# A change to a kernel

A Trainium2 kernel in raw Bass. Each change is traced through the code before it is run; then its result is given, and at the end why.

## The inputs

From the reference program:

~~~python
D_MODEL = 1024
BATCH = 1
SEQ = 256
DEPTH = 1
DEC_BATCH = 1
DEC_SEQ = 1024
PAST_LEN = 128
N_ATTN_HEADS = 8
N_KV_HEADS = 2
ATTN_HEAD_DIM = 64
WINDOW = 128
ATTN_BLOCK = 128
ROPE_THETA = 10000.0
N_GLA_HEADS = 4
GLA_KEY_DIM = 64
GLA_VALUE_DIM = 128
GLA_GATE_RANK = 16
GLA_GATE_NORMALIZER = 16.0
GLA_CHUNK = 64
D_FF = 2816
EPS = 1e-6
ATTN_Q = N_ATTN_HEADS * ATTN_HEAD_DIM
ATTN_KV = N_KV_HEADS * ATTN_HEAD_DIM
GLA_QK = N_GLA_HEADS * GLA_KEY_DIM
GLA_V = N_GLA_HEADS * GLA_VALUE_DIM
MIX_WIDTH = ATTN_Q + GLA_V
IN_SPLIT_OFFSETS = [ATTN_Q, ATTN_Q + ATTN_KV, ATTN_Q + 2 * ATTN_KV, ATTN_Q + 2 * ATTN_KV + GLA_QK, ATTN_Q + 2 * ATTN_KV + 2 * GLA_QK, ATTN_Q + 2 * ATTN_KV + 2 * GLA_QK + GLA_V, ATTN_Q + 2 * ATTN_KV + 2 * GLA_QK + 2 * GLA_V, ATTN_Q + 2 * ATTN_KV + 2 * GLA_QK + 2 * GLA_V + GLA_GATE_RANK]
IN_PROJ_WIDTH = ATTN_Q + 2 * ATTN_KV + 2 * GLA_QK + 2 * GLA_V + 2 * GLA_GATE_RANK
kernel_name = 'hymba_swa_gla_macaron_encoder'
def setup_inputs(seed: int = 0) -> dict:
    key = jax.random.key(seed)
    ks = jax.random.split(key, 24)
    f32 = jnp.float32
    def w(k, shape, fan_in):
        return jax.random.normal(k, shape, f32) * (fan_in ** -0.5)
    def gain(k, shape):
        return 1.0 + 0.01 * jax.random.normal(k, shape, f32)
    return {
        'x_prompt': jax.random.normal(ks[0], (BATCH, SEQ, D_MODEL), f32),
        'x_sample': jax.random.normal(ks[1], (DEC_BATCH, DEC_SEQ, D_MODEL), f32),
        'norm_ffn1': gain(ks[2], (DEPTH, D_MODEL)),
        'w_ffn1_gate': w(ks[3], (DEPTH, D_MODEL, D_FF), D_MODEL),
        'w_ffn1_up': w(ks[4], (DEPTH, D_MODEL, D_FF), D_MODEL),
        'w_ffn1_down': w(ks[5], (DEPTH, D_FF, D_MODEL), D_FF),
        'norm_mix': gain(ks[6], (DEPTH, D_MODEL)),
        'w_in': w(ks[7], (DEPTH, D_MODEL, IN_PROJ_WIDTH), D_MODEL),
        'attn_sink': 0.5 * jax.random.normal(ks[8], (DEPTH, N_ATTN_HEADS), f32),
        'w_gla_decay_fwd': w(ks[9], (DEPTH, GLA_GATE_RANK, GLA_QK), GLA_GATE_RANK),
        'b_gla_decay_fwd': 0.1 * jax.random.normal(ks[10], (DEPTH, GLA_QK), f32),
        'w_gla_decay_bwd': w(ks[11], (DEPTH, GLA_GATE_RANK, GLA_QK), GLA_GATE_RANK),
        'b_gla_decay_bwd': 0.1 * jax.random.normal(ks[12], (DEPTH, GLA_QK), f32),
        'gla_out_norm': gain(ks[13], (DEPTH, GLA_VALUE_DIM)),
        'w_out': w(ks[14], (DEPTH, MIX_WIDTH, D_MODEL), MIX_WIDTH),
        'norm_ffn2': gain(ks[15], (DEPTH, D_MODEL)),
        'w_ffn2_gate': w(ks[16], (DEPTH, D_MODEL, D_FF), D_MODEL),
        'w_ffn2_up': w(ks[17], (DEPTH, D_MODEL, D_FF), D_MODEL),
        'w_ffn2_down': w(ks[18], (DEPTH, D_FF, D_MODEL), D_FF),
        'norm_final': gain(ks[19], (D_MODEL,)),
    }
def setup_inputs(seed=0):
    import zlib
    import numpy as np
    out = dict(_drawn_inputs(seed))
    spreads = {}
    factors = {'norm_ffn1': 8.0,
     'norm_mix': 6.739,
     'attn_sink': 8.0,
     'b_gla_decay_fwd': 4.622,
     'b_gla_decay_bwd': 4.784,
     'gla_out_norm': 8.0,
     'norm_ffn2': 8.0,
     'norm_final': 5.676}
    for name, (base, spread) in spreads.items():
        noise = np.random.default_rng([zlib.crc32(name.encode()), seed]).standard_normal(out[name].shape)
        drawn = base * np.exp(spread * noise) if base else spread * noise
        out[name] = __import__('jax').numpy.asarray(drawn.astype(out[name].dtype))
    for name, factor in factors.items():
        out[name] = (out[name] * factor).astype(out[name].dtype)
    return out
~~~

## The kernel

This version passes the check below. Parts that the changes do not touch are left out, as marked.

~~~python
from contextlib import ExitStack
import concourse.bass as bass
import numpy as np
from concourse import mybir
F32 = mybir.dt.float32
F32R = mybir.dt.float32r
BF16 = mybir.dt.bfloat16
ALU = mybir.AluOpType
ACT = mybir.ActivationFunctionType
AX = mybir.AxisListType
P = 128
D_MODEL = 1024
KT = D_MODEL // P
SEQS = (256, 1024)
TOK = sum(SEQS)
TT = TOK // P
D_FF = 2816
GROUPS = D_FF // (2 * P)
CHUNKS = ((0, 512), (512, 512), (1024, 256))
NCH = len(CHUNKS)
NORM_COLS = 256
NORM_STEPS = TOK // NORM_COLS
EPS = 1e-6
HEADS, KV, HD = 8, 2, 64
HPG = HEADS // KV
GLA_HEADS, DK, DV, RANK = 4, 64, 128, 16
GATE_NORM = 16.0
C = 64
SEQ_CHUNKS = tuple(s // C for s in SEQS)
ROW_AK = HEADS * HD
ROW_AV = ROW_AK + KV * HD
ROW_GQ = ROW_AV + KV * HD
ROW_GK = ROW_GQ + GLA_HEADS * DK
ROW_GV = ROW_GK + GLA_HEADS * DK
ROW_GG = ROW_GV + GLA_HEADS * DV
ROW_R = ROW_GG + GLA_HEADS * DV
IN_W = ROW_R + 2 * RANK
IN_TILES = IN_W // P
ROW_E = IN_TILES * P
RAW, SPLIT = 3, 3
U_IN = 6 * GROUPS
U_OUT = U_IN + 1 + IN_TILES
U_FFN2 = U_OUT + KT
U_END = U_FFN2 + 6 * GROUPS
NEG = -1e30
def build(nc, x_prompt, x_sample, norm_ffn1, w_ffn1_gate, w_ffn1_up, w_ffn1_down, norm_mix, w_in, attn_sink,
# ... lines 47 to 50 left out
    with ctx:
        def sb(name, shape, dt=F32, scope=ctx):
            return scope.enter_context(nc.sbuf_tensor(name, shape, dt))
        def sem(name):
            return ctx.enter_context(nc.semaphore(name))
# ... lines 56 to 61 left out
        ones = sb("ones", [P, P])
# ... lines 63 to 73 left out
        with ExitStack() as s:
            s.enter_context(nc.sbuf_tensor("under_stage", [P, 3, TOK], F32))
# ... lines 76 to 82 left out
        with ExitStack() as s:
            s.enter_context(nc.sbuf_tensor("under_o", [P, KT - 1, TOK], F32))
            masks = sb("masks", [P, 2, P], scope=s)
        with ExitStack() as s:
            gg = sb("gg", [P, GLA_HEADS, TOK], scope=s)
        with ExitStack() as s:
            x_in = [sb(f"x_in{t}", [P, D_MODEL], scope=s) for t in range(TT)]
        o_raw = sb("o_raw", [P, KT, TOK])
# ... lines 91 to 103 left out
            k_in = [sb(f"k_in{j}", [P, TOK], scope=s) for j in range(2)]
            k_out = [sb(f"k_out{j}", [P, TOK], scope=s) for j in range(2)]
            gk = sb("gk", [P, TOK], scope=s)
            gvT = sb("gvT", [P, TOK], scope=s)
            gla_vn = [sb(f"gla_vn{j}", [P, TT, DV], scope=s) for j in range(2)]
            gla_kn = sb("gla_kn", [P, TT, P], scope=s)
            gla_a = [sb(f"gla_a{j}", [P, TT, P], scope=s) for j in range(2)]
            gla_dec = sb("gla_dec", [P, DV, TOK // C], scope=s)
        with ExitStack() as s:
            gsq = [sb(f"gsq{j}", [P, TOK], scope=s) for j in range(2)]
        with ExitStack() as s:
            q_in1, q_sw1, probsT = sb("q_in1", [HD, HEADS, P], scope=s), sb("q_sw1", [HD, HEADS, P], scope=s), \
                sb("probsT", [P, 2, 3, P], scope=s)
            grs = sb("grs", [P, GLA_HEADS * TT], scope=s)
            q_in = [sb("q_in0", [HD, HEADS, P], scope=s), q_in1]
            q_sw = [sb("q_sw0", [HD, HEADS, P], scope=s), q_sw1]
            q_rot = [sb(f"q_rot{j}", [HD, HEADS, P], scope=s) for j in range(2)]
            kT = sb("kT", [HD, KV, TOK + 2 * P], scope=s)
            vN = sb("vN", [P, TT + 2, P], scope=s)
# ... lines 123 to 133 left out
        MX, NEGM, DSINK, SUM, ESINK, RDEN = range(6)
        ps = ctx.enter_context(nc.psum_tensor("ps", [P, 8, 512], F32))
        GU, DN = 0, 4
        O_BANKS = (2, 3, 7)
        SUMS = (2, 3, 2)
        psf = ps[:, :, :].rearrange("p b n -> p (b n)")
# ... lines 140 to 142 left out
        LO = RAW
        x_loaded = [sem(f"x_loaded{c}") for c in range(NCH)]
        x_turned, x_kept_act, x_kept_dve = sem("x_turned"), sem("x_kept_act"), sem("x_kept_dve")
        def named(prefix, names):
            return {k: sem(f"{prefix}_{k}") for k in names.split()}
        norm_names = "square sum mean sqrt rstd"
        N1, NM, N2 = (named(n, norm_names + " hi lo") for n in ("norm_ffn1", "norm_mix", "norm_ffn2"))
        NF = named("norm_final", norm_names)
        ffn_names = "gate_used gu_done gate_rs up_rs silu prod hid_hi hid_lo dn_done dn_added"
        A1, A2 = named("ffn1", ffn_names), named("ffn2", ffn_names)
        GU_FREE, DN_USED, DN_FREE = 2, 1, 4
        in_done, in_moved = sem("in_done"), sem("in_moved")
        IN_USED, IN_FREE = 2 * NCH, NCH
        GATE_FREE = NCH
        in_stored = [sem(f"in_stored{j}") for j in range(3)]
        o_hi, o_lo, out_done, out_added = (sem(n) for n in ("o_hi", "o_lo", "out_done", "out_added"))
        G = named("gla", "zeroed ones w_ld ld_tables gate z abs exp ln log scan eb enb diff es e_stored ld_k ld_v "
# ... lines 160 to 162 left out
        gn = named("gla_norm", "ld silu square sum mean sqrt rstd spread scaled gated")
        T = named("attn", "ld pads cosd sind keys vT vN window qcos qsin qrot s max negm dsink p es den rden turned "
                          "pT_act pT_dve pv o_nat oT o_kept")
        S_FREE, P_FREE, PT_FREE, ON_FREE, OT_FREE = 8, 4, 1, 2, 1
        t_ld = [sem(f"attn_ld{j}") for j in range(2)]
        y_scaled, y_turned, y_kept = sem("y_scaled"), sem("y_turned"), sem("y_kept")
        y_stored = [sem(f"y_stored{j}") for j in range(4)]
        N_CONST_LD = 7
        def col_unit(w, col, cols=P):
            return w[0].rearrange("(k p) n -> p k n", p=P)[:, :, bass.ds(col, cols)]
        def row_unit(w, row):
            return w[0][bass.ds(row, P), :].rearrange("p (k n) -> p k n", k=KT)
        def u_col(n):
            return (2 + 3 * (n % 2)) * 512 + n // 2 * DV
        first_chunks = (0, SEQ_CHUNKS[0])
        last_chunks = (SEQ_CHUNKS[0] - 1, TOK // C - 1)
        block = ctx.enter_context(nc.Block())
        @block.sync
        def _(sp):
            sp.dma_start(ident[:, :], c_ident).then_inc(ld_const, 16)
            def x_load(t):
                src = x_prompt[0][t * P:(t + 1) * P, :] if t < 2 else x_sample[0][(t - 2) * P:(t - 1) * P, :]
                sp.dma_start(x_in[t][:, :], src).then_inc(x_loaded[t // 4], 16)
# ... lines 186 to 192 left out
            def load_unit(unit, slot, src, cols=P):
                sp.wait_ge(w_lo_ready, unit + 1)
                sp.dma_start(w_raw[slot][:, :, 0:cols], src).then_inc(w_loaded[slot], 16)
            def ffn_units(base, wg, wu, wd, i):
                for j, src in enumerate((col_unit(wg, i * 2 * P), col_unit(wu, i * 2 * P),
                                         col_unit(wg, i * 2 * P + P), col_unit(wu, i * 2 * P + P),
                                         row_unit(wd, i * 2 * P), row_unit(wd, i * 2 * P + P))):
                    load_unit(base + j + 6 * i, j % RAW, src)
# ... lines 201 to 219 left out
            def load_q(h):
                for half in range(2):
                    sp.dma_start(gq[h % 3][half * DK:(half + 1) * DK, :],
                                 proj[h * DK + ROW_GQ:(h + 1) * DK + ROW_GQ, :]).then_inc(q_ld[h % 3], 16)
            def load_decays(h):
                for e, to in enumerate((e_fw, k_in, k_out)):
                    row = ROW_E + (3 * h + e) * P
                    sp.dma_start(to[h % 2][:, :], proj[row:row + P, :]).then_inc(e_ld[h % 2], 16)
            def load_k(h):
                for half in range(2):
                    sp.dma_start(gk[half * DK:(half + 1) * DK, :], proj[h * DK + ROW_GK:(h + 1) * DK + ROW_GK, :]
                                 ).then_inc(G["ld_k"], 16)
            def load_v(h):
                sp.dma_start(gvT[:, :], proj[h * DV + ROW_GV:(h + 1) * DV + ROW_GV, :]).then_inc(G["ld_v"], 16)
            load_k(0)
            load_decays(0)
# ... lines 236 to 257 left out
            for h in range(GLA_HEADS):
                sp.dma_start(gg[:, h, :], proj[ROW_GG + h * DV:ROW_GG + (h + 1) * DV, :]).then_inc(gn["ld"], 16)
            ak = proj[ROW_AK:ROW_AK + KV * HD, :].rearrange("(g d) n -> d g n", d=HD)
            aq = proj[0:HEADS * HD, :].rearrange("(h d) n -> d h n", d=HD)
            halves = [(slice(a * HD // 2, (a + 1) * HD // 2), slice((1 - a) * HD // 2, (2 - a) * HD // 2)) for a in range(2)]
            sp.dma_start(kT[:, :, P:P + TOK], ak).then_inc(T["ld"], 16)
            for to, of in halves:
                sp.dma_start(k_sw[to, :, :], ak[of, :, :]).then_inc(T["ld"], 16)
            sp.dma_start(vT[:, :], proj[ROW_AV:ROW_AV + KV * HD, :]).then_inc(T["ld"], 16)
            sp.dma_start(cos[:, :], c_cos).then_inc(T["ld"], 16)
            sp.dma_start(sin[:, :], c_sin).then_inc(T["ld"], 16)
            sp.dma_start(window_f[:, :, :, :], c_window).then_inc(T["ld"], 16)
            def q_loads(b, p):
                cols = bass.ds(b * P, P)
                sp.dma_start(q_in[p][:, :, :], aq[:, :, cols]).then_inc(t_ld[p], 16)
                for to, of in halves:
                    sp.dma_start(q_sw[p][to, :, :], aq[of, :, cols]).then_inc(t_ld[p], 16)
            q_loads(0, 0)
            sp.wait_ge(gn["sum"], GLA_HEADS)
            q_loads(1, 1)
            with sp.Fori(1, TT // 2) as i:
# ... lines 279 to 292 left out
        def _(pool):
            pool.sem_inc(w_lo_ready, LO)
            def split_lo(unit, slot):
                pool.wait_ge(w_hi_ready, unit + 1)
                nc.gpsimd.tensor_tensor(w_lo[slot][:, :, :], w_raw[slot][:, :, :], w_hi[slot][:, :, :].bitcast(F32),
                                        ALU.subtract).then_inc(w_lo_ready, 1)
# ... lines 299 to 301 left out
                    split_lo(3 * i + j, j)
            for u in range(early // 3 * 3, early):
                split_lo(u, u % 3)
            for h in range(GLA_HEADS):
                p = h % 2
                pool.wait_ge(e_ld[p], 48 * (h // 2 + 1))
                pool.wait_ge(G["ld_k"], 32 * (h + 1))
                nc.gpsimd.tensor_tensor(k_in[p][:, :], gk[:, :], k_in[p][:, :], ALU.mult).then_inc(G["ke"], 1)
                nc.gpsimd.tensor_tensor(k_out[p][:, :], gk[:, :], k_out[p][:, :], ALU.mult).then_inc(G["ks"], 1)
            pool.wait_ge(T["ld"], 7 * 16)
            with pool.Fori(0, TT // 2) as i:
                for p in range(2):
                    b = 2 * i + p
                    cols = bass.ds(b * P, P)
                    pool.wait_ge(t_ld[p], 48 * i + 48)
                    nc.gpsimd.tensor_tensor(q_in[p][:, :, :], q_in[p][:, :, :],
                                            cos[:, cols].unsqueeze(1).to_broadcast([HD, HEADS, P]),
                                            ALU.mult).then_inc(T["qcos"], 1)
                    nc.gpsimd.tensor_tensor(q_sw[p][:, :, :], q_sw[p][:, :, :],
                                            sin[:, cols].unsqueeze(1).to_broadcast([HD, HEADS, P]),
                                            ALU.mult).then_inc(T["qsin"], 1)
                    pool.wait_ge(T["qcos"], b + 1)
                    pool.wait_ge(T["qsin"], b + 1)
                    pool.wait_ge(T["s"], HPG * b - 2 * HPG + S_FREE + 4)
                    nc.gpsimd.tensor_tensor(q_rot[p][:, :, :], q_in[p][:, :, :], q_sw[p][:, :, :],
                                            ALU.add).then_inc(T["qrot"], 1)
            rest = U_END - early
            with pool.Fori(0, rest // 3) as i:
# ... lines 330 to 334 left out
        def _(act):
# ... lines 336 to 341 left out
            act.sem_inc(T["o_kept"], OT_FREE)
            def split_hi(unit, slot):
                uses = 16 * (unit // RAW + 1) if isinstance(unit, int) else unit
                act.wait_ge(w_loaded[slot], uses)
                nc.scalar.activation(w_hi[slot][:, :, :], w_raw[slot][:, :, :], ACT.Copy).then_inc(w_hi_ready, 1)
            def loads_of(base, per, i, j):
                return 16 * (base // RAW + j // RAW + 1) + 16 * (per // RAW) * i
            def gained_hi(N, gain, c, k):
                c0, n = CHUNKS[c]
                nc.scalar.activation(h_hi[:, k, c0:c0 + n], xT[:, k, c0:c0 + n], ACT.Copy,
                                     scale=gains[:, gain, k:k + 1]).then_inc(N["hi"], 1)
            def squares(N, c, k, idx, ring):
                c0, n = CHUNKS[c]
                if idx >= ring:
                    act.wait_ge(N["sum"], idx - ring + 1)
                nc.scalar.activation(square[idx % ring][:, 0:n], xT[:, k, c0:c0 + n], ACT.Square
                                     ).then_inc(N["square"], 1)
            def root(N, c):
                c0, n = CHUNKS[c]
                act.wait_ge(N["mean"], c + 1)
                nc.scalar.activation(rstd[:, c0:c0 + n], rstd[:, c0:c0 + n], ACT.Sqrt).then_inc(N["sqrt"], 1)
            def split_second(A, base):
                act.wait_ge(w_loaded[1], loads_of(base, 6, 0, 1))
                nc.scalar.activation(w_hi[1][:, :, :], w_raw[1][:, :, :], ACT.Copy).then_inc(w_hi_ready, 1)
            def ffn_body(A, base, i, first=False, last=False):
                def split(j):
                    act.wait_ge(w_loaded[j % RAW], loads_of(base, 6, i, j))
                    nc.scalar.activation(w_hi[j % SPLIT][:, :, :], w_raw[j % RAW][:, :, :],
                                         ACT.Copy).then_inc(w_hi_ready, 1)
# ... lines 371 to 374 left out
                for s in range(6):
# ... lines 376 to 379 left out
                    act.wait_ge(A["gate_rs"], 6 * i + s + 1)
                    nc.scalar.activation(silu[s % 2][:, 0:n], scaled_g[s % 2][:, 0:n], ACT.Silu).then_inc(A["silu"], 1)
                    act.wait_ge(A["prod"], 6 * i + s + 1)
                    nc.scalar.activation(hid_hi[:, t, c0:c0 + n], prod[s % 2][:, 0:n],
# ... lines 384 to 429 left out
            def split_ahead(i, j, w):
                act.wait_ge(in_done, IN_USED + NCH * w - NCH)
                act.wait_ge(w_loaded[(j + 1) % RAW], loads_of(U_IN, 3, i, j + 1))
                nc.scalar.activation(w_hi[(j + 1) % SPLIT][:, :, :], w_raw[(j + 1) % RAW][:, :, :],
                                     ACT.Copy).then_inc(w_hi_ready, 1)
            def store(j, w):
                act.wait_ge(in_moved, IN_FREE + NCH * w + NCH)
                act.dma_start(proj[bass.ds((w - 1) * P, P), :], stage[j][:, :]).then_inc(in_stored[j], 16)
            def load_decay(h):
                act.wait_ge(G["gate"], NCH * h + NCH)
                for half, (wd, bd) in enumerate(((w_gla_decay_fwd, b_gla_decay_fwd), (w_gla_decay_bwd, b_gla_decay_bwd))):
                    act.dma_start(w_dec[2 * RANK:2 * RANK + 1, half * DK:(half + 1) * DK],
                                  bd[:, bass.ds(h * DK, DK)]).then_inc(G["w_ld"], 16)
                    act.dma_start(w_dec[half * RANK:(half + 1) * RANK, half * DK:(half + 1) * DK],
                                  wd[0][:, bass.ds(h * DK, DK)]).then_inc(G["w_ld"], 16)
            def log_gate(h):
                act.wait_ge(G["e_stored"], 48 * h + 48)
                for c, (c0, n) in enumerate(CHUNKS):
                    act.wait_ge(G["gate"], NCH * h + NCH + c + 1)
                    nc.scalar.activation(gla_z[:, c0:c0 + n], ps[:, c, 0:n], ACT.Copy).then_inc(G["z"], 1)
                act.wait_ge(G["z"], GATE_FREE + NCH * h + NCH)
                nc.scalar.activation(gla_t[:, :], gla_z[:, :], ACT.Abs).then_inc(G["abs"], 1)
                act.wait_ge(G["abs"], h + 1)
                nc.scalar.activation(gla_t[:, :], gla_t[:, :], ACT.Exp, scale=-1.0).then_inc(G["exp"], 1)
                act.wait_ge(G["exp"], h + 1)
                nc.scalar.activation(gla_t[:, :], gla_t[:, :], ACT.Ln, bias=1.0).then_inc(G["ln"], 1)
            def decays(h):
                act.wait_ge(G["scan"], 2 * h + 2)
                nc.scalar.activation(gla_t[:, :], gla_b[:, :], ACT.Exp, scale=1.0 / GATE_NORM).then_inc(G["eb"], 1)
                act.wait_ge(G["diff"], 2 * h + 2)
                nc.scalar.activation(gla_z[:, :], gla_z[:, :], ACT.Exp, scale=1.0 / GATE_NORM).then_inc(G["es"], 1)
                act.wait_ge(G["eb"], h + 1)
                nc.scalar.activation(gla_b[:, :], gla_b[:, :], ACT.Exp, scale=-1.0 / GATE_NORM).then_inc(G["enb"], 1)
                act.wait_ge(G["enb"], h + 1)
                act.wait_ge(G["es"], h + 1)
                for e, decay in enumerate((gla_t, gla_b, gla_z)):
                    act.dma_start(proj[bass.ds(h * 3 * P + (ROW_E + e * P), P), :], decay[:, :]
                                  ).then_inc(G["e_stored"], 16)
# ... lines 468 to 485 left out
            def turned(h, name, done, to):
                for c, (c0, n) in enumerate(CHUNKS):
                    act.wait_ge(G[name], NCH * h + c + 1)
                    nc.scalar.copy(to[:, c0 // P:(c0 + n) // P, :],
                                   ps[:, 4 + c, 0:n].rearrange("p (t d) -> p t d", d=P)).then_inc(G[done], 1)
# ... lines 491 to 507 left out
            for h in range(GLA_HEADS):
# ... lines 509 to 511 left out
                for start, parity in ((0, 0), (1, 1)):
                    for a, b in zip(first_chunks, last_chunks):
                        n = len(range(a + start, b, 2))
                        col = u_col(a + start)
                        nc.scalar.copy(gla_s[h % 2][0:DK, :, a + start + 1:b + 1:2],
                                       psf[0:DK, col:col + n * DV].rearrange("p (n d) -> p d n", d=DV)
                                       ).then_inc(G["u_fw"], 1)
                if h + 1 < GLA_HEADS:
                    turned(h + 1, "vT", "vN", gla_vn[(h + 1) % 2])
                    turned(h + 1, "kT", "kN", gla_kn)
                    spread(h + 1)
                for c, (c0, n) in enumerate(CHUNKS):
                    act.wait_ge(G["o"], NCH * h + c + 1)
                    nc.scalar.copy(o_raw[:, 4 + h, c0:c0 + n], ps[:, O_BANKS[c], 0:n]).then_inc(G["o_kept"], 1)
            act.wait_ge(G["o_kept"], NCH * GLA_HEADS)
            for h in range(GLA_HEADS):
                if h >= 2:
                    act.wait_ge(gn["sum"], h - 1)
                nc.scalar.activation(gsq[h % 2][:, :], o_raw[:, 4 + h, :], ACT.Square).then_inc(gn["square"], 1)
            act.wait_ge(gn["mean"], 1)
            nc.scalar.activation(grs[:, :], grs[:, :], ACT.Sqrt).then_inc(gn["sqrt"], 1)
            for j in range(3):
                act.wait_ge(T["vT"], j + 1)
                c0, n = CHUNKS[j]
                nc.scalar.copy(vN[:, 1 + c0 // P:1 + (c0 + n) // P, :],
                               ps[:, 4 + j, 0:n].rearrange("p (t d) -> p t d", d=P)).then_inc(T["vN"], 1)
            act.wait_ge(gn["ld"], 16 * GLA_HEADS)
            for h in range(GLA_HEADS):
                nc.scalar.activation(gg[:, h, :], gg[:, h, :], ACT.Silu).then_inc(gn["silu"], 1)
            act.wait_ge(T["ld"], 7 * 16)
            nc.scalar.copy(window[:, :, :, :], window_f[:, :, :, :]).then_inc(T["window"], 1)
            act.wait_ge(T["window"], 1)
            act.wait_ge(T["keys"], 1)
            act.wait_ge(T["vN"], 3)
            def attend(u, i, r, first, drain):
                st = stats[r % 4]
                if not drain:
                    act.wait_ge(T["negm"], u + 1)
                    for e in range(2):
                        nc.scalar.activation(probs[r % 4][:, e, :], ps[:, 2 * (r % 2) + e, 0:3 * P], ACT.Exp,
                                             bias=st[:, NEGM, e:e + 1], scale=HD ** -0.5,
                                             accum_out=st[:, SUM, e:e + 1]).then_inc(T["p"], 1)
                    act.wait_ge(T["dsink"], u + 1)
                    nc.scalar.activation(st[:, ESINK, :], st[:, DSINK, :], ACT.Exp).then_inc(T["es"], 1)
                if not (first and r < 2) and not (drain and r >= 2):
                    act.wait_ge(T["turned"], u - 1)
                    nc.scalar.copy(probsT[:, 0, :, :],
                                   ps[:, 4, 0:3 * P].rearrange("p (j q) -> p j q", j=3)).then_inc(T["pT_act"], 1)
                if not (first and r < 4):
                    act.wait_ge(T["oT"], u - 3)
                    cols = bass.ds((2 * i + (r - 4) // 4) * P, P)
                    nc.scalar.copy(o_raw[:, (r - 4) % 4, cols], ps[:, 7, 0:P]).then_inc(T["o_kept"], 1)
            for r in range(8):
                attend(r, 0, r, True, False)
# ... lines 566 to 568 left out
            for r in range(4):
                attend(TT // 2 * 8 + r, TT // 2, r, False, True)
            act.wait_ge(T["o_kept"], OT_FREE + HPG * TT)
            act.wait_ge(T["s"], S_FREE + HPG * TT)
            for c, (c0, n) in enumerate(CHUNKS):
                for k in range(KT):
                    nc.scalar.activation(h_hi[:, k, c0:c0 + n], o_raw[:, k, c0:c0 + n], ACT.Copy).then_inc(o_hi, 1)
            for n in range(KT):
                if n < KT - 2:
# ... lines 578 to 611 left out
        def _(dve):
# ... lines 613 to 624 left out
            def gained_lo(N, gain, c, k, idx):
                c0, n = CHUNKS[c]
                dve.wait_ge(N["hi"], idx + 1)
                v.scalar_tensor_tensor(out=h_lo[:, k, c0:c0 + n], in0=xT[:, k, c0:c0 + n], scalar=gains[:, gain, k:k + 1],
                                       in1=h_hi[:, k, c0:c0 + n].bitcast(F32), op0=ALU.mult, op1=ALU.subtract
                                       ).then_inc(N["lo"], 1)
            def mean(N, c, bank):
                c0, n = CHUNKS[c]
                dve.wait_ge(N["sum"], KT * (c + 1) if N is not N2 else KT * NCH)
                v.tensor_scalar(rstd[:, c0:c0 + n], ps[:, bank, 0:n], 1.0 / D_MODEL, EPS, ALU.mult, ALU.add
                                ).then_inc(N["mean"], 1)
            def invert(N, c):
                c0, n = CHUNKS[c]
                dve.wait_ge(N["sqrt"], c + 1)
                v.reciprocal(rstd[:, c0:c0 + n], rstd[:, c0:c0 + n]).then_inc(N["rstd"], 1)
# ... lines 640 to 679 left out
            def ffn(A, N, last):
                with dve.Fori(0, GROUPS - 1) as i:
                    ffn_body(A, N, i)
                ffn_body(A, N, GROUPS - 1, last)
            def to_mix(c):
                for k in range(KT):
                    gained_lo(NM, 1, c, k, KT * c + k)
                if c:
                    mean(NM, c - 1, SUMS[c - 1])
                if c == NCH - 1:
                    invert(NM, 0)
                    invert(NM, 1)
# ... lines 692 to 703 left out
            def in_unit(i, j, w):
                dve.wait_ge(in_stored[j], 16 + 16 * i)
                for c, (c0, n) in enumerate(CHUNKS):
                    dve.wait_ge(in_done, IN_USED + NCH * w + c + 1)
                    v.tensor_tensor(stage[j][:, c0:c0 + n], rstd[:, c0:c0 + n], ps[:, 4 + c, 0:n],
                                    ALU.mult).then_inc(in_moved, 1)
            fw, bw = slice(0, DK), slice(DK, P)
            def cumulate(h):
                dve.wait_ge(G["ln"], h + 1)
                v.scalar_tensor_tensor(out=gla_z[:, :], in0=gla_z[:, :], scalar=0.0, in1=gla_t[:, :],
                                       op0=ALU.min, op1=ALU.subtract).then_inc(G["log"], 1)
                dve.wait_ge(G["log"], h + 1)
                v.tensor_tensor_scan(gla_b[fw, :], reset[fw, :], gla_z[fw, :], 0.0, ALU.mult, ALU.add
# ... lines 717 to 743 left out
            def query(h):
                p = h % 2
                dve.wait_ge(e_ld[p], 48 * (h // 2 + 1))
                dve.wait_ge(q_ld[h % 3], 32 * (h // 3 + 1))
                v.scalar_tensor_tensor(out=gq[h % 3][:, :], in0=gq[h % 3][:, :], scalar=DK ** -0.5, in1=e_fw[p][:, :],
                                       op0=ALU.mult, op1=ALU.mult).then_inc(G["qe"], 1)
            def mask(h, chunks):
                a = gla_a[h % 2]
                for c in chunks:
# ... lines 753 to 760 left out
                    dve.wait_ge(G["masking"], 2 * (NCH * h + c + 1))
                    v.tensor_tensor(a[:, t0:t1, :], a[:, t0:t1, :], back, ALU.add).then_inc(G["masked"], 1)
            query(0)
            query(1)
            mask(0, range(NCH))
            for h in range(GLA_HEADS):
# ... lines 767 to 770 left out
                for start in range(2):
                    for a, b in zip(first_chunks, last_chunks):
# ... lines 773 to 775 left out
                        v.tensor_copy(s[bw, :, n0 - 1:b:2], psf[bw, col:col + n * DV].rearrange("p (n d) -> p d n", d=DV)
                                      ).then_inc(G["u_bw"], 1)
                if h + 1 < GLA_HEADS:
                    mask(h + 1, (0,))
                dve.wait_ge(G["decay"], 4 * h + 4)
                dve.wait_ge(G["u_bw"], 4 * h + 4)
                flat, dec = s[:, :, :].rearrange("p d n -> p (d n)"), gla_dec[:, :, :].rearrange("p d n -> p (d n)")
                v.tensor_tensor_scan(flat[bw, ::-1], dec[bw, ::-1], flat[bw, ::-1], 0.0, ALU.mult, ALU.add
                                     ).then_inc(G["state"], 1)
                dve.wait_ge(G["u_fw"], 4 * h + 4)
                v.tensor_tensor_scan(flat[fw, :], dec[fw, :], flat[fw, :], 0.0, ALU.mult, ALU.add
                                     ).then_inc(G["state"], 1)
                if h + 1 < GLA_HEADS:
                    mask(h + 1, (1, 2))
                if h + 2 < GLA_HEADS:
                    query(h + 2)
            dve.wait_ge(gn["sum"], GLA_HEADS)
            v.tensor_scalar(grs[:, :], ps[:, 0, 0:GLA_HEADS * TT], 1.0 / DV, EPS, ALU.mult, ALU.add
                            ).then_inc(gn["mean"], 1)
            dve.wait_ge(gn["sqrt"], 1)
            v.reciprocal(grs[:, :], grs[:, :]).then_inc(gn["rstd"], 1)
            dve.wait_ge(T["ld"], 7 * 16)
            v.memset(kT[:, :, 0:P], 0.0).then_inc(T["pads"], 1)
            v.memset(kT[:, :, P + TOK:], 0.0).then_inc(T["pads"], 1)
            v.memset(vN[:, 0, :], 0.0).then_inc(T["pads"], 1)
            v.memset(vN[:, TT + 1, :], 0.0).then_inc(T["pads"], 1)
            keys = kT[:, :, P:P + TOK]
# ... lines 803 to 805 left out
                            ).then_inc(T["sind"], 1)
            dve.wait_ge(T["cosd"], 1)
            dve.wait_ge(T["sind"], 1)
            v.tensor_tensor(keys, keys, k_sw[:, :, :], ALU.add).then_inc(T["keys"], 1)
            for h in range(GLA_HEADS):
                for c, (c0, n) in enumerate(CHUNKS):
                    r = NCH * h + c
                    o = o_raw[:, 4 + h, c0:c0 + n]
                    dve.wait_ge(gn["spread"], r + 1)
                    v.scalar_tensor_tensor(out=o, in0=o, scalar=gla_gain[:, 0:1], in1=ps[:, 2 + r % 6, 0:n],
                                           op0=ALU.mult, op1=ALU.mult).then_inc(gn["scaled"], 1)
                    if c == 0:
                        dve.wait_ge(gn["silu"], h + 1)
                    dve.wait_ge(gn["scaled"], r + 1)
                    v.tensor_tensor(o, o, gg[:, h, c0:c0 + n], ALU.mult).then_inc(gn["gated"], 1)
            def attend(u, r, first, drain):
                st = stats[r % 4]
                t = r % 4
                if not drain:
                    dve.wait_ge(T["s"], S_FREE + u + 1)
                    v.reduce_max(st[:, MX, :], ps[:, 2 * (r % 2):2 * (r % 2) + 2, 0:3 * P], AX.X).then_inc(T["max"], 1)
                    dve.wait_ge(T["max"], u + 1)
                    v.scalar_tensor_tensor(out=st[:, NEGM, :], in0=st[:, MX, :], scalar=-HD ** -0.5,
                                           in1=neg_sinks[:, 2 * t:2 * t + 2], op0=ALU.mult, op1=ALU.min
                                           ).then_inc(T["negm"], 1)
                    dve.wait_ge(T["negm"], u + 1)
                    v.tensor_tensor(st[:, DSINK, :], st[:, NEGM, :], sinks[:, 2 * t:2 * t + 2], ALU.add
                                    ).then_inc(T["dsink"], 1)
                if not (first and r < 3) and not (drain and r >= 3):
                    old = stats[(r - 3) % 4]
                    dve.wait_ge(T["pv"], u - 2)
                    if not (first and r < 5):
                        dve.wait_ge(T["oT"], u - 4)
                    for e in range(2):
                        v.tensor_scalar(o_nat[(r - 3) % 2][:, e * HD:(e + 1) * HD], ps[:, 6, e * HD:(e + 1) * HD],
                                        old[:, RDEN, e:e + 1], None, ALU.mult).then_inc(T["o_nat"], 1)
                if not (first and r < 2) and not (drain and r >= 2):
                    dve.wait_ge(T["turned"], u - 1)
                    v.tensor_copy(probsT[:, 1, :, :],
                                  ps[:, 5, 0:3 * P].rearrange("p (j q) -> p j q", j=3)).then_inc(T["pT_dve"], 1)
                if not (first and r < 1) and not (drain and r >= 1):
                    new = stats[(r - 1) % 4]
                    dve.wait_ge(T["es"], u)
                    v.tensor_tensor(new[:, RDEN, :], new[:, SUM, :], new[:, ESINK, :], ALU.add).then_inc(T["den"], 1)
                    dve.wait_ge(T["den"], u)
                    v.reciprocal(new[:, RDEN, :], new[:, RDEN, :]).then_inc(T["rden"], 1)
# ... lines 852 to 879 left out
            def normalize(c):
                c0, n = CHUNKS[c]
                dve.wait_ge(NF["rstd"], c + 1)
                for k in range(KT):
                    v.scalar_tensor_tensor(out=normed[:, k, c0:c0 + n], in0=xT[:, k, c0:c0 + n],
                                           scalar=gains[:, 3, k:k + 1], in1=rstd[:, c0:c0 + n],
                                           op0=ALU.mult, op1=ALU.mult).then_inc(y_scaled, 1)
            def to_final(c):
                if c == 1:
                    mean(NF, 0, SUMS[0])
                    invert(NF, 0)
# ... lines 891 to 899 left out
        def _(pe):
# ... lines 901 to 906 left out
            def mm3(out, wslot, wk, rhs_hi, rhs_lo, first, last, width=P):
                hi, lo = w_hi[wslot][:, wk, 0:width], w_lo[wslot][:, wk, 0:width]
                mm(out, hi, rhs_hi, start=first, stop=False)
                mm(out, hi, rhs_lo, start=False, stop=False)
                return mm(out, lo, rhs_hi, start=False, stop=last)
            def project(bank, c, wslot, width=P):
                c0, n = CHUNKS[c]
                for k in range(KT):
                    last = mm3(ps[0:width, bank, 0:n], wslot, k, h_hi[:, k, c0:c0 + n], h_lo[:, k, c0:c0 + n],
                               k == 0, k == KT - 1, width)
                return last
            def sums(N, c, bank):
                if c == 2:
                    pe.wait_ge(N["mean"], 1)
                for k in range(KT):
                    pe.wait_ge(N["square"], KT * c + k + 1)
                    mm(ps[:, bank, 0:CHUNKS[c][1]], ones[:, :], square[(KT * c + k) % 2][:, 0:CHUNKS[c][1]],
                       start=(k == 0), stop=(k == KT - 1)).then_inc(N["sum"], 1)
            def h_ready(N, c):
                pe.wait_ge(N["lo"], KT * (c + 1))
# ... lines 927 to 955 left out
            def ffn(A, N, base, after):
                with pe.Fori(0, GROUPS - 1) as i:
                    ffn_body(A, N, base, i)
                ffn_body(A, N, base, GROUPS - 1, after)
# ... lines 960 to 978 left out
            def in_unit(slot, w, width=P):
                pe.wait_ge(w_lo_ready, LO + U_IN + w + 1)
                for c in range(NCH):
                    if c == 2 and width < P:
                        sums(NM, c, SUMS[c])
                    h_ready(NM, c)
                    pe.wait_ge(in_moved, NCH * w + c + 1)
                    project(4 + c, c, slot, width).then_inc(in_done, 1)
            def gates(h):
                pe.wait_ge(G["w_ld"], 64 * h + 64)
                pe.wait_ge(G["z"], NCH * h + GATE_FREE)
                for c, (c0, n) in enumerate(CHUNKS):
                    mm(ps[:, c, 0:n], w_dec[:, :], rT[:, c0:c0 + n], start=True, stop=True).then_inc(G["gate"], 1)
            in_unit(0, 0, 2 * RANK)
            pe.wait_ge(in_moved, IN_FREE + NCH)
            pe.wait_ge(G["ones"], 1)
            pe.wait_ge(NM["mean"], NCH)
            with pe.Fori(0, GLA_HEADS) as i:
# ... lines 997 to 1004 left out
            def turn(h, name, done, before, x):
                for c, (c0, n) in enumerate(CHUNKS):
                    if before:
                        pe.wait_ge(G[before], NCH * h + c + 1)
                    for t in range(c0 // P, (c0 + n) // P):
                        last = nc.tensor.transpose(ps[:, 4 + c, t * P - c0:(t + 1) * P - c0],
                                                   x[:, t * P:(t + 1) * P], ident[:, :])
                    last.then_inc(G[name], 1)
            def scores(h, c):
                c0, n = CHUNKS[c]
                pe.wait_ge(G["qe"], h + 1)
                pe.wait_ge(G["ke"], h + 1)
                if NCH * h + c:
                    pe.wait_ge(G["masked"], NCH * h + c)
                for t in range(c0 // P, (c0 + n) // P):
                    for d in range(2):
                        rows = slice(d * DK, (d + 1) * DK)
                        last = mm(ps[:, d, t * P - c0:(t + 1) * P - c0], k_in[h % 2][rows, t * P:(t + 1) * P],
                                  gq[h % 3][rows, t * P:(t + 1) * P], start=True, stop=True)
                last.then_inc(G["scores"], 1)
            def prepare(h):
                scores(h, 0)
                pe.wait_ge(G["ld_v"], 16 * (h + 1))
                if h:
                    pe.wait_ge(G["u_fw"], 4 * h)
                    pe.wait_ge(G["u_bw"], 4 * h)
                turn(h, "vT", "vN", None, gvT)
                pe.wait_ge(G["ks"], h + 1)
                turn(h, "kT", "kN", "vN", k_out[h % 2])
                scores(h, 1)
                scores(h, 2)
            prepare(0)
            for h in range(GLA_HEADS):
                p = h % 2
                pe.wait_ge(G["kN"], NCH * (h + 1))
                if h:
                    pe.wait_ge(G["o_kept"], NCH * h)
                for parity in range(2):
                    for n in range(parity, TOK // C, 2):
                        rows = slice(parity * C, parity * C + C)
                        last = mm(psf[:, u_col(n):u_col(n) + DV], gla_kn[rows, n // 2, :], gla_vn[p][rows, n // 2, :],
                                  start=True, stop=True)
                last.then_inc(G["u"], 1)
                if h + 1 < GLA_HEADS:
                    prepare(h + 1)
                pe.wait_ge(G["masked"], NCH * (h + 1))
                pe.wait_ge(G["state"], 2 * (h + 1))
                pe.wait_ge(G["u_fw"], 4 * (h + 1))
                for c, (c0, n) in enumerate(CHUNKS):
                    for t in range(c0 // P, (c0 + n) // P):
                        o = ps[:, O_BANKS[c], t * P - c0:(t + 1) * P - c0]
                        mm(o, gla_vn[p][:, t, :], gla_a[p][:, t, :], start=True, stop=False)
                        for e in range(2):
                            m = 2 * t + e
                            last = mm(o[:, e * C:(e + 1) * C], gla_s[p][:, :, m],
                                      gq[h % 3][:, m * C:(m + 1) * C], start=False, stop=(e == 1))
                    last.then_inc(G["o"], 1)
            for h in range(GLA_HEADS):
                pe.wait_ge(gn["square"], h + 1)
                for t in range(TT):
                    last = mm(ps[:, 0, h * TT + t:h * TT + t + 1], gsq[h % 2][:, t * P:(t + 1) * P], ones[:, 0:1],
                              start=True, stop=True)
                last.then_inc(gn["sum"], 1)
            pe.wait_ge(T["ld"], 7 * 16)
            for c, (c0, n) in enumerate(CHUNKS):
                for t in range(c0 // P, (c0 + n) // P):
                    last = nc.tensor.transpose(ps[:, 4 + c, t * P - c0:(t + 1) * P - c0],
                                               vT[:, t * P:(t + 1) * P], ident[:, :])
                last.then_inc(T["vT"], 1)
            pe.wait_ge(T["vN"], 3)
            pe.wait_ge(gn["rstd"], 1)
            for h in range(GLA_HEADS):
                for c, (c0, n) in enumerate(CHUNKS):
                    r = NCH * h + c
                    if r >= 6:
                        pe.wait_ge(gn["scaled"], r - 5)
                    for t in range(c0 // P, (c0 + n) // P):
                        last = mm(ps[:, 2 + r % 6, t * P - c0:(t + 1) * P - c0],
                                  grs[:, h * TT + t:h * TT + t + 1].to_broadcast([P, P]), ident[:, :],
                                  start=True, stop=True)
                    last.then_inc(gn["spread"], 1)
            pe.wait_ge(gn["scaled"], NCH * GLA_HEADS)
            pe.wait_ge(const_bf, 1)
            pe.wait_ge(T["pads"], 4)
            pe.wait_ge(T["keys"], 1)
            pe.wait_ge(T["window"], 1)
            pe.wait_ge(T["vN"], 3)
            pe.wait_ge(gn["gated"], NCH * GLA_HEADS)
            def attend(u, i, r, first, drain):
                if not drain:
                    t, blk = r % 4, 2 * i + r // 4
                    pe.wait_ge(T["qrot"], blk + 1)
                    pe.wait_ge(T["p"], 2 * u + 2)
                    for e in range(2):
                        bank = 2 * (r % 2) + e
                        edges = ps[:, bank, 0:4 * P].rearrange("p (a s q) -> p a s q", a=2, s=2)[:, :, 0, :]
                        mm(edges, ident_bf[:, :], window[:, bass.ds(blk, 1), :, :].rearrange("p b s k -> p (b s) k"),
                           start=True, stop=False, skip_group_check=True)
                        last = mm(ps[:, bank, 0:3 * P], q_rot[r // 4][:, 2 * t + e, :],
                                  kT[:, 2 * t // HPG, bass.ds(blk * P, 3 * P)], start=False, stop=True, skip_group_check=True)
                    last.then_inc(T["s"], 1)
                if not (first and r < 3) and not (drain and r >= 3):
                    blk = 2 * i + (r - 3) // 4
                    pe.wait_ge(T["pT_act"], PT_FREE + u - 2)
                    pe.wait_ge(T["pT_dve"], PT_FREE + u - 2)
                    pe.wait_ge(T["o_nat"], 2 * u - 4)
                    g = 2 * ((r - 3) % 4) // HPG
                    for e in range(2):
                        for j in range(3):
                            last = mm(ps[:, 6, e * HD:(e + 1) * HD], probsT[:, e, j, :],
                                      vN[:, bass.ds(blk + j, 1), g * HD:(g + 1) * HD].rearrange("p a d -> p (a d)"),
                                      start=(j == 0), stop=(j == 2))
                    last.then_inc(T["pv"], 1)
                if not (first and r < 2) and not (drain and r >= 2):
                    pe.wait_ge(T["p"], P_FREE + 2 * u - 2)
                    pe.wait_ge(T["pT_act"], u - 1)
                    pe.wait_ge(T["pT_dve"], u - 1)
                    for e in range(2):
                        for j in range(3):
                            last = nc.tensor.transpose(ps[:, 4 + e, j * P:(j + 1) * P],
                                                       probs[(r - 2) % 4][:, e, j * P:(j + 1) * P], ident[:, :])
                    last.then_inc(T["turned"], 1)
                if not (first and r < 4):
                    pe.wait_ge(T["o_nat"], ON_FREE + 2 * u - 6)
                    pe.wait_ge(T["o_kept"], u - 3)
                    nc.tensor.transpose(ps[:, 7, 0:P], o_nat[(r - 4) % 2][:, :], ident[:, :]).then_inc(T["oT"], 1)
            for r in range(8):
# ... lines 1132 to 1137 left out
            def out_unit(n, slot):
                pe.wait_ge(w_lo_ready, LO + U_OUT + n + 1)
                for c in range(NCH):
                    pe.wait_ge(o_lo, KT * (c + 1))
                    pe.wait_ge(out_added, NCH * n + c + 1)
                    project(c, c, slot).then_inc(out_done, 1)
                    if c == 0 and n:
                        tile_sums(n - 1)
            def tile_sums(k):
                for c, (_, n) in enumerate(CHUNKS):
                    pe.wait_ge(N2["square"], NCH * k + c + 1)
                    mm(ps[:, 4 + c, 0:n], ones[:, :], square[c][:, 0:n], start=(k == 0), stop=(k == KT - 1)
                       ).then_inc(N2["sum"], 1)
            for n in range(KT):
                out_unit(n, (U_OUT + n) % SPLIT)
# ... lines 1153 to 1174 left out
    last = [SEQS[0] // P - 1, TT - 1]
# ... lines 1176 to 1186 left out
_INS = ["x_prompt", "x_sample", "norm_ffn1", "w_ffn1_gate", "w_ffn1_up", "w_ffn1_down", "norm_mix", "w_in",
        "attn_sink", "w_gla_decay_fwd", "b_gla_decay_fwd", "w_gla_decay_bwd", "b_gla_decay_bwd", "gla_out_norm",
        "w_out", "norm_ffn2", "w_ffn2_gate", "w_ffn2_up", "w_ffn2_down", "norm_final"]
def kernel(**inputs):
# ... lines 1191 to 1194 left out
    for name, a in [(n, inputs[n]) for n in _INS] + list(shape_constants().items()):
        a = np.ascontiguousarray(a)
        arrays[f"in_{name}"] = a
        args.append(nc.dram_tensor(f"in_{name}", a.shape, mybir.dt.from_np(a.dtype), kind="ExternalInput").ap())
    for n, s in enumerate(SEQS):
        args.append(nc.dram_tensor(f"out_{n}", (1, s, D_MODEL), F32, kind="ExternalOutput").ap())
    args.append(nc.dram_tensor("proj", (ROW_E + 3 * GLA_HEADS * P, TOK), F32, kind="Internal").ap())
# ... lines 1202 to 1205 left out
~~~

## The check

Each version is built for the chip and then run in the instruction-level simulator with its race detector on. The run must end, and the outputs must be finite and agree with the reference within bounds. A version can fail by a data race, a semaphore race, a deadlock, NaN or inf, wrong values, a read of memory that it has not written, or a refusal by the build. The simulator fills memory that was never written with NaN and refuses most reads of bytes that still belong to an earlier tile.

## Change 1, to the kernel above

~~~diff
--- before.py
+++ after.py
@@ -110,7 +110,7 @@
             gla_a = [sb(f"gla_a{j}", [P, TT, P], scope=s) for j in range(2)]
             gla_dec = sb("gla_dec", [P, DV, TOK // C], scope=s)
         with ExitStack() as s:
-            gsq = [sb(f"gsq{j}", [P, TOK], scope=s) for j in range(2)]
+            gsq_last = sb("gsq_last", [P, TOK], scope=s)
         with ExitStack() as s:
             q_in1, q_sw1, probsT = sb("q_in1", [HD, HEADS, P], scope=s), sb("q_sw1", [HD, HEADS, P], scope=s), \
                 sb("probsT", [P, 2, 3, P], scope=s)
@@ -172,6 +172,8 @@
             return w[0].rearrange("(k p) n -> p k n", p=P)[:, :, bass.ds(col, cols)]
         def row_unit(w, row):
             return w[0][bass.ds(row, P), :].rearrange("p (k n) -> p k n", k=KT)
+        gsq = [o_raw[:, 6, :], o_raw[:, 6, :], o_raw[:, 7, :], gsq_last[:, :]]
+        GLA_SUMS = 7 * 512 + 2 * P
         def u_col(n):
             return (2 + 3 * (n % 2)) * 512 + n // 2 * DV
         first_chunks = (0, SEQ_CHUNKS[0])
@@ -308,6 +310,12 @@
                 pool.wait_ge(G["ld_k"], 32 * (h + 1))
                 nc.gpsimd.tensor_tensor(k_in[p][:, :], gk[:, :], k_in[p][:, :], ALU.mult).then_inc(G["ke"], 1)
                 nc.gpsimd.tensor_tensor(k_out[p][:, :], gk[:, :], k_out[p][:, :], ALU.mult).then_inc(G["ks"], 1)
+            pool.wait_ge(G["o_kept"], NCH * GLA_HEADS)
+            pool.wait_ge(gn["square"], GLA_HEADS)
+            for h in range(GLA_HEADS):
+                pool.wait_ge(gn["silu"], h + 1)
+                nc.gpsimd.tensor_tensor(o_raw[:, 4 + h, :], o_raw[:, 4 + h, :], gg[:, h, :], ALU.mult
+                                        ).then_inc(gn["gated"], 1)
             pool.wait_ge(T["ld"], 7 * 16)
             with pool.Fori(0, TT // 2) as i:
                 for p in range(2):
@@ -523,11 +531,14 @@
                 for c, (c0, n) in enumerate(CHUNKS):
                     act.wait_ge(G["o"], NCH * h + c + 1)
                     nc.scalar.copy(o_raw[:, 4 + h, c0:c0 + n], ps[:, O_BANKS[c], 0:n]).then_inc(G["o_kept"], 1)
-            act.wait_ge(G["o_kept"], NCH * GLA_HEADS)
+                if h:
+                    act.wait_ge(gn["sum"], h)
+                act.wait_ge(G["o_kept"], NCH * (h + 1))
+                act.wait_ge(G["masked"], NCH * min(h + 2, GLA_HEADS))
+                nc.scalar.activation(gsq[h], o_raw[:, 4 + h, :], ACT.Square).then_inc(gn["square"], 1)
+            act.wait_ge(gn["ld"], 16 * GLA_HEADS)
             for h in range(GLA_HEADS):
-                if h >= 2:
-                    act.wait_ge(gn["sum"], h - 1)
-                nc.scalar.activation(gsq[h % 2][:, :], o_raw[:, 4 + h, :], ACT.Square).then_inc(gn["square"], 1)
+                nc.scalar.activation(gg[:, h, :], gg[:, h, :], ACT.Silu).then_inc(gn["silu"], 1)
             act.wait_ge(gn["mean"], 1)
             nc.scalar.activation(grs[:, :], grs[:, :], ACT.Sqrt).then_inc(gn["sqrt"], 1)
             for j in range(3):
@@ -535,9 +546,6 @@
                 c0, n = CHUNKS[j]
                 nc.scalar.copy(vN[:, 1 + c0 // P:1 + (c0 + n) // P, :],
                                ps[:, 4 + j, 0:n].rearrange("p (t d) -> p t d", d=P)).then_inc(T["vN"], 1)
-            act.wait_ge(gn["ld"], 16 * GLA_HEADS)
-            for h in range(GLA_HEADS):
-                nc.scalar.activation(gg[:, h, :], gg[:, h, :], ACT.Silu).then_inc(gn["silu"], 1)
             act.wait_ge(T["ld"], 7 * 16)
             nc.scalar.copy(window[:, :, :, :], window_f[:, :, :, :]).then_inc(T["window"], 1)
             act.wait_ge(T["window"], 1)
@@ -790,7 +798,7 @@
                 if h + 2 < GLA_HEADS:
                     query(h + 2)
             dve.wait_ge(gn["sum"], GLA_HEADS)
-            v.tensor_scalar(grs[:, :], ps[:, 0, 0:GLA_HEADS * TT], 1.0 / DV, EPS, ALU.mult, ALU.add
+            v.tensor_scalar(grs[:, :], psf[:, GLA_SUMS:GLA_SUMS + GLA_HEADS * TT], 1.0 / DV, EPS, ALU.mult, ALU.add
                             ).then_inc(gn["mean"], 1)
             dve.wait_ge(gn["sqrt"], 1)
             v.reciprocal(grs[:, :], grs[:, :]).then_inc(gn["rstd"], 1)
@@ -812,12 +820,9 @@
                     r = NCH * h + c
                     o = o_raw[:, 4 + h, c0:c0 + n]
                     dve.wait_ge(gn["spread"], r + 1)
+                    dve.wait_ge(gn["gated"], h + 1)
                     v.scalar_tensor_tensor(out=o, in0=o, scalar=gla_gain[:, 0:1], in1=ps[:, 2 + r % 6, 0:n],
                                            op0=ALU.mult, op1=ALU.mult).then_inc(gn["scaled"], 1)
-                    if c == 0:
-                        dve.wait_ge(gn["silu"], h + 1)
-                    dve.wait_ge(gn["scaled"], r + 1)
-                    v.tensor_tensor(o, o, gg[:, h, c0:c0 + n], ALU.mult).then_inc(gn["gated"], 1)
             def attend(u, r, first, drain):
                 st = stats[r % 4]
                 t = r % 4
@@ -1033,6 +1038,12 @@
                 turn(h, "kT", "kN", "vN", k_out[h % 2])
                 scores(h, 1)
                 scores(h, 2)
+            def head_sums(h):
+                pe.wait_ge(gn["square"], h + 1)
+                for t in range(TT):
+                    last = mm(psf[:, GLA_SUMS + h * TT + t:GLA_SUMS + h * TT + t + 1], gsq[h][:, t * P:(t + 1) * P],
+                              ones[:, 0:1], start=True, stop=True)
+                last.then_inc(gn["sum"], 1)
             prepare(0)
             for h in range(GLA_HEADS):
                 p = h % 2
@@ -1047,6 +1058,8 @@
                 last.then_inc(G["u"], 1)
                 if h + 1 < GLA_HEADS:
                     prepare(h + 1)
+                if h:
+                    head_sums(h - 1)
                 pe.wait_ge(G["masked"], NCH * (h + 1))
                 pe.wait_ge(G["state"], 2 * (h + 1))
                 pe.wait_ge(G["u_fw"], 4 * (h + 1))
@@ -1059,12 +1072,7 @@
                             last = mm(o[:, e * C:(e + 1) * C], gla_s[p][:, :, m],
                                       gq[h % 3][:, m * C:(m + 1) * C], start=False, stop=(e == 1))
                     last.then_inc(G["o"], 1)
-            for h in range(GLA_HEADS):
-                pe.wait_ge(gn["square"], h + 1)
-                for t in range(TT):
-                    last = mm(ps[:, 0, h * TT + t:h * TT + t + 1], gsq[h % 2][:, t * P:(t + 1) * P], ones[:, 0:1],
-                              start=True, stop=True)
-                last.then_inc(gn["sum"], 1)
+            head_sums(GLA_HEADS - 1)
             pe.wait_ge(T["ld"], 7 * 16)
             for c, (c0, n) in enumerate(CHUNKS):
                 for t in range(c0 // P, (c0 + n) // P):
~~~

### Trace

1. The hunks, in order.
 - SBUF: two `gsq` tiles become one `gsq_last` [P, TOK], 5120 bytes per partition instead of 10240.
 - Helpers: `gsq` becomes o_raw[:,6], o_raw[:,6], o_raw[:,7], gsq_last. `GLA_SUMS` = 7*512+256 = 3840, which is bank 7, columns 256 to 295.
 - Pool: waits on `G["o_kept"]` 12, `gn["square"]` 4 and `gn["silu"]` h+1, then four whole-head multiplies by `gg`, each raising `gn["gated"]`.
 - Act: each square moves into the head loop with waits on sum, o_kept and masked. The silus move before `mean`.
 - DVE: `mean` reads the new columns, the scale waits for `gated` h+1, and the twelve gating multiplies go.
 - PE: `head_sums(h-1)` enters head iteration h, and `head_sums(3)` follows the loop.

2. Does the square of head 2 overwrite the masks? `under_o` covers KT-1 = 7 rows, so `masks` lies on o_raw[:,7,0:256]. Squares 0 and 1 go to row 6. Square 2 goes to row 7 after `act.wait_ge(G["masked"], NCH * min(h + 2, GLA_HEADS))`, which is 12, all masks done. That wait needs `mask(3,(1,2))` and PE's `prepare(3)`. The latter uses act's `turned(3)`, earlier in act's own iteration 2, so no cycle forms. Part of `mask` is left out, but its final `masked` increments are printed. Closed.

3. Are square buffers reused too early? Square 1 overwrites row 6 after `gn["sum"]` 1, raised by `head_sums(0)`. Head 2's o copy overwrites row 6 after `G["o"]` 7, and PE issues `head_sums(1)` before those matmuls. Head 3's copy to row 7 waits for `G["o"]` 10, behind `head_sums(2)`. The Trainium skill's tensor-engine page states that matmuls complete in program order, so the buffers are safe. `gsq_last` is overwritten by `q_loads(1, 1)` only after sum 4.

4. Do squares and sums wait in a circle? PE iteration 1: `prepare(2)`, then `head_sums(0)` waits for square 1, from act's iteration 0. Iteration 2 waits for square 2, whose sum-1 wait was met in iteration 1. Iteration 3 waits for square 3, from act's iteration 2, whose waits are sum 2 and masked 12. `head_sums(3)` waits for square 4, which needs sum 3, given by `head_sums(2)`. All are met.

5. Do the sums keep their values in bank 7? `u_col(19)` is 5*512+9*128 = 3712, so u ends at column 3840, exactly `GLA_SUMS`. O for chunk 2 uses columns 0 to 255. Later `start=True` matmuls in bank 7 clear written bits, not data, and each sum is a single start/stop matmul. Values survive. Disjoint columns do not settle concurrency in one bank, since the skill's PSUM page has collisions per bank and quadrant whatever the columns.

6. Who else may access bank 7 during `head_sums(h-1)`? The o copy of head h-1 finished before square h, through `act.wait_ge(G["o_kept"], NCH * (h + 1))`. The u copies of head h also read bank 7: odd n from 13 to 19 reaches columns 3584 to 3839 for n = 17 and 19. Act reads them on partitions 0 to 63, DVE on 64 to 127.
 - Iteration 1: `prepare(2)` waits for `u_fw` 8 and `u_bw` 8 before its turn, so the reads are finished when `head_sums(0)` issues.
 - Iteration 2: `prepare(3)` waits for 12 and 12 likewise.
 - Iteration 3: `if h + 1 < GLA_HEADS` is false. PE issues u(3), raises `G["u"]`, then goes straight to `head_sums(2)`, whose only wait is `pe.wait_ge(gn["square"], h + 1)` = 3. The guards `G["state"]` 8 and `G["u_fw"]` 16 stand after it.

7. Can square 3 order those reads? It is act's square at the end of iteration 2. Act's iteration-3 u copies come later, and DVE's u copies have no tie to it. So ten N=1 matmuls write all 128 partitions of bank 7 while act and DVE copy head 3's u. The o_kept 9 wait concerns head 2's o. Nothing orders the pair.

8. Would they meet in time? The 20 matmuls of u(3) come first, and square 2, about 1.25 µs of act work by the ScalarE rate, can run beneath them. When u(3) ends, the sums and both sets of copies become ready together. The printed slices cover 1280 u columns per engine across banks 2 to 7, so reads touch bank 7 about when ten separate weight loads and matmuls write it. An overlap is likely. The exact wait lines before the copies are left out, but no unseen wait on act or DVE could involve `head_sums(2)` unless it named `gn["sum"]` 3; nothing printed suggests that. PSUM_COLLISION is the hardware name of this event.

9. Is the moved gating legal? GpSimd reads o_raw and gg, both SBUF, and never PSUM. The in-place multiply waits for square 4, so no square sees a gated value. o_kept 12 covers the copies. `gg` lies on o_raw rows 0 to 3, away from squares in rows 6 and 7. DVE's scale waits for `gated` h+1, and gating before scaling gives the same product. Closed.

10. Do the `gated` counts agree? Pool raises it once per head: 1, 2, 3, 4. The DVE increments, once per chunk, are removed. PE still executes `pe.wait_ge(gn["gated"], NCH * GLA_HEADS)` = 12 before attention. No hunk touches that line and no printed line adds the other eight. The old twelve matched it exactly. PE therefore stops, `T["s"]` never rises, and act, DVE and Pool stop behind it. This hang is certain if reached.

11. Remaining places. The DVE `mean` reads bank 7 after sum 4, behind all o matmuls. PE's vT transposes use banks 4 to 6. `spread` reaches bank 7 at r = 5 only after `gn["rstd"]` 1, so the mean's read is over. Silu before `mean` needs only `gn["ld"]`, which the visible loader raises before its own wait for sum 4; loader lines before it are left out.

12. Weighing. Two faults stand. The unordered bank-7 accesses occur in head 3, before the normalisation. The hang on `gated` comes at the entry to attention and is certain there. With the race detector on, the bank conflict is met first. If it goes unflagged, the hang is what remains. The forecast is a PSUM bank conflict between `head_sums(2)` and the u copies of head 3, with deadlock second.

Verdict before the run: it fails with a data race (chance of passing: 2 in 100).

### Result

The version failed with a data race.

~~~text
PsumBankConflict: PSUM bank conflict (core 0): DVE READ(ps) and the earlier PE WRITE(ps) both use PSUM bank 7, partitions 64-95, and nothing orders them: the earlier instruction is PE instruction #6620 and engine DVE is only synchronized with PE instructions through #6610.
Prior Instruction I-5719 :  PE Matmult out=[dt.float32@ps_set+3869:[[4096, 128], [1, 1]]] in=[dt.float32@ones_set:[[128, 128], [1, 1]], dt.float32@o_raw_set+10112:[[10240, 128], [1, 128]]] start_tensor_calc=True stop_tensor_calc=True tile_size=(128, 128) tile_position=(0, 0)  update:S[gla_norm_sum]++1
Current Instruction I-2565 : DVE TensorCopy out=[dt.float32@gla_s1_set+163844:[[2560, 64], [20, 128], [2, 8]]] in=[dt.float32@ps_set+264960:[[4096, 64], [1, 128], [128, 8]]]  update:S[gla_u_bw]++1
~~~

## Trying a fix

Steps 6 and 7 found this fault. Output `ps_set+3869` is `GLA_SUMS` + 29, the last sum of `head_sums(2)`; DVE's input 264960 is partition 64, column 2816, head 3's odd u copy. A repair can put the sums behind both engines' copies. Step 10's `gated` count needs mending too.

~~~diff
--- before.py
+++ after.py
@@ -1059,9 +1059,9 @@
                 if h + 1 < GLA_HEADS:
                     prepare(h + 1)
-                if h:
-                    head_sums(h - 1)
                 pe.wait_ge(G["masked"], NCH * (h + 1))
                 pe.wait_ge(G["state"], 2 * (h + 1))
                 pe.wait_ge(G["u_fw"], 4 * (h + 1))
+                if h:
+                    head_sums(h - 1)
                 for c, (c0, n) in enumerate(CHUNKS):
                     for t in range(c0 // P, (c0 + n) // P):
@@ -1098,5 +1098,5 @@
             pe.wait_ge(T["window"], 1)
             pe.wait_ge(T["vN"], 3)
-            pe.wait_ge(gn["gated"], NCH * GLA_HEADS)
+            pe.wait_ge(gn["gated"], GLA_HEADS)
             def attend(u, i, r, first, drain):
                 if not drain:
~~~

`G["state"]` 8 follows DVE's wait for `u_bw` 16, and `G["u_fw"]` 16 covers act's copies, so bank 7 is idle when `head_sums(2)` issues. The sums still precede the o matmuls that protect the square buffers. None of the three waits needs the sum that is now behind them, so no cycle forms. Pool's four `gated` increments meet the new count. The remaining risk is a left-out wait on `gated`, or a fault after head 3 not yet reached. Chance of passing: 88 in 100.

The patched version passed the check.

The run confirms the two hunks together; neither was run alone, nor the patched version on a chip. The move cures the conflict but orders more than needed in head 3: besides their square, `head_sums(2)` needs only the u copies finished, yet it now also waits for both state scans of head 3. The wait for `G["masked"]` 12 adds nothing there, because act waits for the same count before the square that `head_sums(2)` needs. In trips 1 and 2 the move adds no order behind the scans: `scores(h + 1, 2)` in `prepare(h + 1)` already waits for a mask that DVE makes after both scans of head h. The sums of heads 0 to 2 stay inside the head loop, and `head_sums(3)` stays after it. No other printed place needs mending.

## Why change 1 failed

The message shows the rule: two engines, same bank, overlapping partitions, nothing ordering them; disjoint columns do not help. Before change 1 the sums ran in bank 0 after the loop, behind the waits for `G["state"]` and `G["u_fw"]`.

The Trainium skill's PSUM page gives a TensorE write against a VectorE read in one bank and quadrant as an error with mostly wrong reads, so on a chip the fault strikes whenever the two accesses meet in time. The version was not run there.

The trace in hindsight. The forecast was right. Steps 6 and 7 decided it. Step 6 is false in "Act reads them": for odd n act's ranges `range(a + start, b, 2)` stop at n = 17, so act reads only columns 3584 to 3711 of bank 7, and n = 19 is left to DVE. Step 8 is false in "1280 u columns per engine": act copies 2+8+1+7 = 18 chunks, 2304 columns. Its overlap in time was a guess. Step 8 allowed for unseen waits; the message settles that none ordered DVE. An act conflict on n = 17 is likely, but the message does not name it. Step 10's hang stands in the failing version (four increments against a wait for 12) but was not reached; the patched version waits for `GLA_HEADS`, which is 4, and runs to the end.

To carry over. When matmuls are moved earlier in a loop into free columns of a shared PSUM bank, check in every trip, above all the last where a guarded helper is skipped, that a wait orders them against every other engine's reads and writes of that bank in the same 32-partition quadrants. When increments go from per chunk to per head, recount every wait on that semaphore.
